# Attention score matmuls issued ahead over alternating PSUM banks, with the V low split and one row's projection fill re-timed

A Trainium2 kernel in raw Bass, reviewed for correctness before it was run.

## The reference

~~~python
import math
import jax, jax.numpy as jnp
from jax import lax
import numpy as np
D_MODEL = 1024
BATCH = 1
SEQ = 1024
DEPTH = 2
N_A_LAYERS = DEPTH // 2
N_B_LAYERS = DEPTH - N_A_LAYERS
CONV_WIDTH = 31
N_HEADS = 8
HEAD_DIM = D_MODEL // N_HEADS // 2
V_DIM = 2 * HEAD_DIM
QK_WIDTH = N_HEADS * 2 * HEAD_DIM
V_WIDTH = N_HEADS * V_DIM
D_FF = -(-(8 * D_MODEL) // (3 * 256)) * 256
Q_BLOCK = 128
EPS = 1e-6
kernel_name = "yoco_conformer_diffattn_alibi"
def rmsnorm(x, g):
    x32 = x.astype(jnp.float32)
    y = x32 * lax.rsqrt(jnp.mean(x32 * x32, axis=-1, keepdims=True) + EPS)
    return (y * g.astype(jnp.float32)).astype(x.dtype)
def layernorm(x, g, b):
    x32 = x.astype(jnp.float32)
    mu = jnp.mean(x32, axis=-1, keepdims=True)
    xc = x32 - mu
    y = xc * lax.rsqrt(jnp.mean(xc * xc, axis=-1, keepdims=True) + EPS)
    return (y * g.astype(jnp.float32) + b.astype(jnp.float32)).astype(x.dtype)
def alibi_slopes():
    return jnp.asarray((2.0 ** (-8.0 * np.arange(1, N_HEADS + 1) / N_HEADS)).astype(np.float32))
def conformer_conv(h, pw1_w, pw1_b, dw_w, dw_b, ln_g, ln_b, pw2_w, pw2_b):
    u = h @ pw1_w + pw1_b
    a, gate = jnp.split(u, 2, axis=-1)
    u = a * jax.nn.sigmoid(gate)
    u = lax.conv_general_dilated(
        u, dw_w[:, None, :].astype(u.dtype), window_strides=(1,),
        padding=((CONV_WIDTH - 1, 0),),
        dimension_numbers=("NWC", "WIO", "NWC"),
        feature_group_count=D_MODEL) + dw_b
    u = jax.nn.silu(layernorm(u, ln_g, ln_b))
    return u @ pw2_w + pw2_b
def diff_attention(h, k, v, w_q, lam_q1, lam_k1, lam_q2, lam_k2, subln_g, w_o, lambda_init):
    B, S, _ = h.shape
    q = (h @ w_q).reshape(B, S, N_HEADS, 2, HEAD_DIM)
    lam = (jnp.exp(jnp.sum(lam_q1.astype(jnp.float32) * lam_k1.astype(jnp.float32)))
           - jnp.exp(jnp.sum(lam_q2.astype(jnp.float32) * lam_k2.astype(jnp.float32)))
           + lambda_init)
    slopes = alibi_slopes()
    scale = HEAD_DIM ** -0.5
    outs = []
    for i in range(S // Q_BLOCK):
        end = (i + 1) * Q_BLOCK
        q_blk = q[:, i * Q_BLOCK:end]
        k_pre = k[:, :end]
        v_pre = v[:, :end]
        s = jnp.einsum("bqhcd,bkhcd->bhcqk", q_blk, k_pre,
                       preferred_element_type=jnp.float32) * scale
        t_pos = i * Q_BLOCK + jnp.arange(Q_BLOCK)
        s_pos = jnp.arange(end)
        dist = (t_pos[:, None] - s_pos[None, :]).astype(jnp.float32)
        bias = jnp.where(dist >= 0, -slopes[:, None, None] * dist, -jnp.inf)
        p = jax.nn.softmax(s + bias[None, :, None], axis=-1)
        attn = p[:, :, 0] - lam * p[:, :, 1]
        outs.append(jnp.einsum("bhqk,bkhe->bqhe", attn.astype(v.dtype), v_pre))
    o = jnp.concatenate(outs, axis=1)
    o = rmsnorm(o, subln_g) * (1.0 - lambda_init)
    return o.reshape(B, S, V_WIDTH) @ w_o
def swiglu(h, w1, w3, w2):
    return (jax.nn.silu(h @ w1) * (h @ w3)) @ w2
def setup_inputs(seed: int = 0) -> dict:
    key = jax.random.key(seed)
    ks = iter(jax.random.split(key, 32))
    f32 = jnp.float32
    def nrm(shape, scale):
        return jax.random.normal(next(ks), shape, f32) * scale
    def gain(shape):
        return 1.0 + nrm(shape, 0.02)
    D = D_MODEL
    return {
        "x": nrm((BATCH, SEQ, D), 1.0),
        "conv_norm_g": gain((N_A_LAYERS, D)),
        "pw1_w": nrm((N_A_LAYERS, D, 2 * D), D ** -0.5),
        "pw1_b": nrm((N_A_LAYERS, 2 * D), 0.02),
        "dw_w": nrm((N_A_LAYERS, CONV_WIDTH, D), CONV_WIDTH ** -0.5),
        "dw_b": nrm((N_A_LAYERS, D), 0.02),
        "conv_ln_g": gain((N_A_LAYERS, D)),
        "conv_ln_b": nrm((N_A_LAYERS, D), 0.02),
        "pw2_w": nrm((N_A_LAYERS, D, D), D ** -0.5),
        "pw2_b": nrm((N_A_LAYERS, D), 0.02),
        "kv_norm_g": gain((D,)),
        "w_k": nrm((D, QK_WIDTH), D ** -0.5),
        "w_v": nrm((D, V_WIDTH), D ** -0.5),
        "attn_norm_g": gain((N_B_LAYERS, D)),
        "w_q": nrm((N_B_LAYERS, D, QK_WIDTH), D ** -0.5),
        "lambda_q1": nrm((N_B_LAYERS, HEAD_DIM), 0.1),
        "lambda_k1": nrm((N_B_LAYERS, HEAD_DIM), 0.1),
        "lambda_q2": nrm((N_B_LAYERS, HEAD_DIM), 0.1),
        "lambda_k2": nrm((N_B_LAYERS, HEAD_DIM), 0.1),
        "subln_g": gain((N_B_LAYERS, V_DIM)),
        "w_o": nrm((N_B_LAYERS, V_WIDTH, D), V_WIDTH ** -0.5),
        "ffn_norm_g": gain((DEPTH, D)),
        "ffn_w1": nrm((DEPTH, D, D_FF), D ** -0.5),
        "ffn_w3": nrm((DEPTH, D, D_FF), D ** -0.5),
        "ffn_w2": nrm((DEPTH, D_FF, D), D_FF ** -0.5),
        "final_norm_g": gain((D,)),
    }
def reference(x, conv_norm_g, pw1_w, pw1_b, dw_w, dw_b, conv_ln_g, conv_ln_b, pw2_w, pw2_b,
              kv_norm_g, w_k, w_v, attn_norm_g, w_q, lambda_q1, lambda_k1, lambda_q2, lambda_k2,
              subln_g, w_o, ffn_norm_g, ffn_w1, ffn_w3, ffn_w2, final_norm_g):
    B, S, _ = x.shape
    k = None
    v = None
    for layer in range(DEPTH):
        if layer < N_A_LAYERS:
            x = x + conformer_conv(rmsnorm(x, conv_norm_g[layer]), pw1_w[layer], pw1_b[layer],
                                   dw_w[layer], dw_b[layer], conv_ln_g[layer], conv_ln_b[layer],
                                   pw2_w[layer], pw2_b[layer])
        else:
            j = layer - N_A_LAYERS
            lambda_init = 0.8 - 0.6 * math.exp(-0.3 * layer)
            x = x + diff_attention(rmsnorm(x, attn_norm_g[j]), k, v, w_q[j],
                                   lambda_q1[j], lambda_k1[j], lambda_q2[j], lambda_k2[j],
                                   subln_g[j], w_o[j], lambda_init)
        x = x + swiglu(rmsnorm(x, ffn_norm_g[layer]), ffn_w1[layer], ffn_w3[layer], ffn_w2[layer])
        if layer == N_A_LAYERS - 1:
            kv_in = rmsnorm(x, kv_norm_g)
            k = (kv_in @ w_k).reshape(B, S, N_HEADS, 2, HEAD_DIM)
            v = (kv_in @ w_v).reshape(B, S, N_HEADS, V_DIM)
    return rmsnorm(x, final_norm_g)
_drawn_inputs = setup_inputs
def setup_inputs(seed=0):
    import zlib
    import numpy as np
    out = dict(_drawn_inputs(seed))
    spreads = {}
    factors = {'conv_norm_g': 3.462,
     'pw1_b': 2.898,
     'conv_ln_g': 2.968,
     'conv_ln_b': 3.198,
     'kv_norm_g': 4.477,
     'attn_norm_g': 6.401,
     'lambda_k2': 4.003,
     'subln_g': 6.205,
     'ffn_norm_g': 2.88,
     'final_norm_g': 2.812}
    for name, (base, spread) in spreads.items():
        noise = np.random.default_rng([zlib.crc32(name.encode()), seed]).standard_normal(out[name].shape)
        drawn = base * np.exp(spread * noise) if base else spread * noise
        out[name] = __import__('jax').numpy.asarray(drawn.astype(out[name].dtype))
    for name, factor in factors.items():
        out[name] = (out[name] * factor).astype(out[name].dtype)
    return out
~~~

## The kernel before

This version passed the check below.

Parts that the change does not touch are left out, as marked.

~~~python
import math
from contextlib import ExitStack
from dataclasses import dataclass
import concourse.bass as bass
from concourse import mybir
F32 = mybir.dt.float32
F32R = mybir.dt.float32r
F16 = mybir.dt.float16
ALU = mybir.AluOpType
ACT = mybir.ActivationFunctionType
AX_X = mybir.AxisListType.X
P = 128
D = 1024
T = 1024
HT = 512
KC = D // P
TB = T // P
F = 2816
FC = F // P
CW = 31
PAD = CW - 1
HEADS = 8
HD = 64
EPS = 1e-6
LAMBDA_INIT = 0.8 - 0.6 * math.exp(-0.3)
QK_SCALE = HD ** -0.5
Q_SHIFT = 2.0 ** -9
MASKED = -65504.0
RING = 4
LA, LB = 0, 1
# ... lines 31 to 79 left out
BEHIND = (5, 4)
AGAIN = PW1 + 2 * KC
# ... lines 82 to 88 left out
TAIL = F1.block0 + F1.blocks()
BLOCKS = TAIL
CHUNKS0 = F1.sizes[0]
UNITS = FC - CHUNKS0
PRODUCTS = 7
ALL_PRODUCTS = PRODUCTS * UNITS
USLOTS = 8
HC = KC // 2
A11, S2, A12, S1, S3, S4, A22 = range(PRODUCTS)
E_Q6, E_11, E_U4, E_22, E_U3, E_12, E_21 = range(1, 8)
READS = 7
UBANKS = (6, 7, 4, 5, 0, 1, 2, 3)
PAIRS = FC // 2
FIRST = (0, PAIRS, 1, PAIRS + 1)
D_11, D_12, D_S2, D_S1, D_S3, D_S4, D_22 = range(PRODUCTS)
STEPS_D = PRODUCTS * PAIRS
DOWN_BANKS = ((2, 3, 6, 7), (4, 5, 0, 1))
def each(*adds):
    return [(n, *add) for n in range(HC) for add in adds]
DOWN_ADDS = (each(("sum", (0, 0))), each(("product", (0, 0))),
             each(("product", "sum")) + each(("sum", (0, 1))), each(("product", (0, 1)), ("product", (1, 1))),
             each(("product", "sum")) + each(("sum", (1, 1))), each(("product", (0, 1))) + each(("sum", (1, 0))),
             each(("product", (1, 0))))
ADD_FROM = 4
T_1, T_2, T_3, T_4 = range(4)
HIDDEN_SUM = {D_22: T_4, D_S3: T_3, D_S2: T_2, D_S1: T_1}
RINGED = {D_12: (0, 1), D_S2: (1, 0), D_S1: (0, 0), D_S4: (0, 1), D_22: (1, 1)}
KEPT = {D_11: (0, 0), D_S2: (1, 1)}
SUMS_OF = {D_S2: 2, D_S1: 1, D_S4: 1}
DRING = 6
SUM_AHEAD = 2
GRING = 8
EARLY = 4
AHEAD = 8
# ... lines 123 to 125 left out
LOAD_STEPS = [d for d in range(STEPS_D) if d // PAIRS != D_S3]
LOAD_SEMS = 8
# ... lines 128 to 132 left out
HIDDEN_LOADS = [d for d in range(STEPS_D) if not from_tiles(d)]
# ... lines 134 to 136 left out
def adds_through(p, n=None):
    before = sum(len(a) for a in DOWN_ADDS[:p])
    if n is None:
        return before + len(DOWN_ADDS[p])
    return before + max(i for i, (m, what, _) in enumerate(DOWN_ADDS[p]) if m == n and what == "product") + 1
def ubank(q):
    return UBANKS[q % len(UBANKS)]
# ... lines 144 to 149 left out
Y_BLOCKS = (4, 5, 6, 7, 0, 1, 2, 3)
PAIRS1 = ((0, LA), (0, LB), (1, LA), (2, LA), (1, LB), (2, LB), (3, LA), (4, LA), (3, LB), (5, LA), (6, LA), (7, LA),
          (6, LB), (7, LB), (5, LB), (4, LB))
RAW_EARLY_PAIR = 2
RAW_ORDER = (12, 13, 14, 15) + tuple(range(12))
RAW_EARLY = 4
RAW_BANKS = (4, 5, 4, 5) + (5, 0, 1) * 4
# ... lines 157 to 160 left out
SHARE = (12, 14, 14, 13, 13, 12, 12, 12)
SHARE_B = 15
TAP_BUFS = 3
LOW_AT = {(0, 9): 4, (0, 12): 5, (2, 15): 6, (4, 2): 10, (4, 8): 11, (4, 12): 12, (4, 16): 13, (5, 4): 14, (5, 9): 15}
GLU_AT = {(0, 5): (0, LB), (0, 18): (1, LA), (1, 14): (2, LA), (2, 12): (1, LB), (3, 15): (4, LA), (4, 7): (3, LB),
          (5, 12): (6, LA), (6, 5): (7, LA), (7, 6): (6, LB), (7, 16): (7, LB)}
JOIN_AT = {(1, 8): 0, (2, 8): 1, (3, 3): 2, (4, 5): 3, (5, 8): 4, (6, 6): 5, (7, 6): 6}
SQUARES_V, SQUARES_G = (3, 5, 7), (2, 4, 6)
# ... lines 169 to 197 left out
ADDED_UP = (SUM_LN_A, SUM_F0A, SUM_LN_B, SUM_F0B, SUM_ATT_A, SUM_ATT_B, SUM_F1)
SUM_MATMULS = (1, 1, 1, 1, 1, 1, 2)
def square(v, k, hf=0):
    return v * KC + k if v < SUM_F1 else v * KC + 2 * k + hf
def sums_through(v, j):
    return sum(SUM_MATMULS[:v]) + j + 1
def adds_for(v):
    return len(SQUARES_V) if v == SUM_LN_A else KC - 1
def squares_added(v, k, hf=0):
    return sum(map(adds_for, ADDED_UP[:ADDED_UP.index(v)])) + (k if v < SUM_F1 else 2 * k - 1 + hf)
Y_TURN_AT = {(D_22, 5): 0, (D_22, 6): 1, (D_22, 7): 2, (D_22, 8): 3}
PARTED = (4, 5)
def y_behind(d):
    return Y_TURN_AT.get((d // PAIRS, d % PAIRS)) if d >= 0 else None
OP_PW1, OP_LN_A, OP_F0A, OP_LN_B, OP_F0B, OP_ATT, OP_F1 = 0, 2, 3, 4, 5, 6, 8
TAPS0 = 16
VEC_BEHIND = 3
LAST_X = 3 * P
BLOCKS_PER_CHUNK = 6
CONV_OPS = on_vector(LB, 0) + 2
JOIN_SLOT = 10
LAST_JOIN_AT, MEAN_AT = KC * BLOCKS_PER_CHUNK + 2, KC * BLOCKS_PER_CHUNK + 5
CENTRE_AT, SUM_AT, ROOT_AT, SCALE_AT, SPLIT_AT = 55, 56, 61, 62, 64
ATT_SPLIT_AT, ATT_ROOT_AT = 4, 14
FILL = [(1, 1, 1, 1), (2, 2, 0, 0), (2, 2, 1, 0), (2, 2, 1, 0), (2, 1, 2, 1), (2, 2, 2, 1), (3, 2, 2, 1), (4, 2, 2, 1)]
LAST_FILL = [(2, 2, 2, 1), (2, 2, 2, 1), (2, 2, 2, 1), (2, 2, 2, 1), (3, 2, 2, 1), (3, 2, 2, 1), (3, 2, 2, 1),
             (5, 2, 2, 2)]
LAST = HEADS - 1
OUT_LEAD = 3
ORDER = [(0, 2, 1, 3, 4, 5)] + [(0, 1, 2, 3, 4, 5)] * (HEADS - 2) + [(0, 2, 4, 1, 3, 5)]
RESULTS = [(n, LA) for n in range(4)] + [(n, LB) for n in range(4)] + [(n, hf) for n in range(4, KC) for hf in (LA, LB)]
STORED = HEADS - 2
OPERAND_AT = {(LAST - 1, 6): ((0, LA), (1, LA), (2, LA)),
              (LAST - 1, 7): ((3, LA), (4, LA), (5, LA), (6, LA)), (LAST, 0): ((0, LB), (1, LB), (2, LB)),
              (LAST, 1): ((3, LB), (4, LB), (5, LB)), (LAST, 3): ((6, LB),), (LAST, 7): ((7, LA),)}
WO_AT = {(LAST - 1, 6): 0, (LAST - 1, 7): 1, (LAST, 0): 2, (LAST, 1): 3}
def projected_through(h, m):
    return 6 * h + ORDER[h].index(m) + 1
def result_at(n, hf):
    return RESULTS.index((n, hf))
def fill_table(h):
    return LAST_FILL if h == LAST else FILL
def unit(h, u):
    if h == LAST:
        return ("r", u // LAST), u % LAST, LAST
    return ("p", h + 1, ORDER[h + 1][u // KC]), u % KC, KC
def units(h, i, part):
    u0 = sum(map(sum, fill_table(h)[:i])) + sum(fill_table(h)[i][:part])
    return range(u0, u0 + fill_table(h)[i][part])
def results_through_row(i):
    return range(sum(map(sum, LAST_FILL[:i + 1])) // LAST)
def wo_split_in(t):
    h, i = t // TB, t % TB
    blocks = [WO_AT[h, i]] if (h, i) in WO_AT else []
    if h == LAST:
        blocks += [RESULTS[j][0] + 4 for j in results_in(i) if RESULTS[j][1]]
    return blocks
def results_in(i):
    return range(len(results_through_row(i - 1)) if i else 0, len(results_through_row(i)))
OUT_UNITS = LAST * 2 * KC
OUT_DONE = sum(map(sum, LAST_FILL))
OPERAND_END = min(2 * KC, len(results_through_row(TB - 1)) + 3)
def row_parts(h, i):
    for part in range(4):
        if part == 1:
            if i == 1 and h:
                yield ("y", h - 1, 1), 0, 1
            if i == 5:
                yield ("y", h, 0), 0, 1
            yield ("w", h, i, 0), 0, 1
        if part == 2 and i < 2:
            yield ("v", h, i), 0, 1
        if part == 3 and i >= 4:
            yield ("w", h, i, 1), 0, 1
        for u in units(h, i, part):
            yield unit(h, u)
    for k, hf in OPERAND_AT.get((h, i), ()):
        yield ("b", k, hf), 0, 1
def through_banks():
    for m in ORDER[0]:
        yield ("p", 0, m), 0, 1
# ... lines 279 to 283 left out
def plan():
    bank, before, idle, holder = {}, {}, [0, 1, 6], {0: None, 1: None, 6: None}
    for key, step, steps in through_banks():
        if key not in bank:
            bank[key] = idle.pop(0)
            before[key] = holder[bank[key]]
            holder[bank[key]] = key
        if step == steps - 1:
            idle.append(bank[key])
    return bank, before
BANK, BEFORE = plan()
OPERAND_TURN = {key[1:]: n for n, key in enumerate(k for k in BANK if k[0] == "b")}
SPLIT_TURN = {key: n for n, key in enumerate(k for k in BANK if k[0] in "wv")}
VECS = {}
# ... lines 298 to 301 left out
NVEC = sum(r for _, r in VECS.values())
DWR = CW * KC // 2
KB = 1024
X_AT = 0
S_AT = 32 * KB
G_AT = S_AT + 64 * KB
RAW_AT = G_AT + 48 * KB
W_AT = RAW_AT + 8 * KB
RSTD_AT = W_AT + 32 * KB
R_AT = RSTD_AT + 4 * KB
SMALL_AT = R_AT + 18 * KB
UP = PAD + HT
def trunk(nc, a, out):
    with ExitStack() as ctx:
# ... lines 316 to 318 left out
        def sem(name):
            return ctx.enter_context(nc.semaphore(name))
# ... lines 321 to 367 left out
        g_dram = nc.dram_tensor("g_dram", (FC, 2, P, HT), F32, kind="Internal").ap()
        t_dram = nc.dram_tensor("t_dram", (4, PAIRS, P, HT), F32, kind="Internal").ap()
# ... lines 370 to 374 left out
        ATl = at("ATl", [P, TB, 2 * P], F32R, G_AT + 8 * KB)
        Qh = at("Qh", [P, T], F32R, G_AT + 16 * KB)
        Ql = at("Ql", [P, T], F32R, G_AT + 20 * KB)
        Kh = at("Kh", [P, T], F32R, G_AT + 24 * KB)
        Kl = at("Kl", [P, T], F32R, G_AT + 28 * KB)
# ... lines 380 to 392 left out
        vS = at("vS", [P, T], F32, R_AT)
        bias = at("bias", [P, T], F16, R_AT + 4 * KB)
        sc0 = at("sc0", [P, 2, T], F32, R_AT + 6 * KB)
        sc1 = at("sc1", [P, T], F32, R_AT + 14 * KB)
# ... lines 397 to 399 left out
        o_dram = nc.dram_tensor("o_dram", (HEADS, P, T), F32, kind="Internal").ap()
# ... lines 401 to 420 left out
        ps = nc.alloc_psum_tensor("ps", [P, 8, HT], F32)
# ... lines 422 to 490 left out
        s_mm = sem("s_mm")
        s_ev = sem("s_ev")
        e_ok = sem("e_ok")
        att_s = sem("att_s")
# ... lines 495 to 552 left out
        block = ctx.enter_context(nc.Block())
        def flat(ap):
            return ap.rearrange("p a b -> p (a b)")
        Q_R, K_R, V_R = range(3)
        SLOT = {Q_R: 0, K_R: 1, V_R: 3}
# ... lines 558 to 595 left out
        def _(sp):
# ... lines 597 to 786 left out
            def store(h):
                sp.wait_ge(o_ev, h + 1)
                sp.dma_start(o_dram[h], flat(orow[:, :, :])).then_inc(o_out, 16)
            def read_back(hf):
                sp.wait_ge(pj_mm, projected_through(LAST, 4 + hf))
# ... lines 792 to 822 left out
        def _(pool):
# ... lines 824 to 878 left out
            def head_bias(h):
                if h:
                    pool.wait_ge(s_ev, 2 * TB * h)
                    pool.wait_ge(bias_ok, 2 * h + 2)
                pool.tensor_scalar(bt, bt, 0.5, 0.0, ALU.mult, ALU.add).then_inc(bias_ok, 1)
# ... lines 884 to 898 left out
        def _(act):
# ... lines 900 to 916 left out
            def root(n, hf, v, j=0, bank=5):
                act.wait_ge(sum_mm, sums_through(v, j))
                act.activation(rstd[:, hf, :], ps[:, bank, :], ACT.Sqrt, bias=eps, scale=1.0 / D).then_inc(std_ok, 1)
            def hi(b):
                if b >= BLOCKS:
# ... lines 922 to 930 left out
                elif b >= F1.block0:
                    act.wait_ge(wo_mm, result_at(KC - 4 + s, LB) + 1 if s else 4 * KC)
                act.activation(flat(ring_hi(b)), flat(raw[b % 2][:, 0:n, :]), ACT.Copy).then_inc(w_hi, 1)
            act.wait_ge(consts, 4)
            act.activation(spare, eps, ACT.Sqrt)
            for t in range(TB):
# ... lines 937 to 939 left out
                act.wait_ge(xss_ok, t + 1)
                act.activation(xrs[:, t:t + 1], xss[:, t:t + 1], ACT.Sqrt, bias=eps, scale=1.0 / D).then_inc(xsd_ok, 1)
                if t == 3:
                    hi(0)
# ... lines 944 to 958 left out
            def gate(n, hf):
# ... lines 960 to 963 left out
                act.activation(tmp[:, q % 2, :], ps[:, 2 * (q % 2), :], ACT.Sigmoid,
                               bias=col("pw1_b", KC + n)).then_inc(sig_ok, 1)
            def pad(n):
                act.wait_ge(u_ok, pair(n, LA) + 1)
# ... lines 968 to 1147 left out
            def att_split(h, r):
# ... lines 1149 to 1152 left out
                else:
                    act.wait_ge(mm, results_through(ATT0 - 1))
                act.activation(flat(Wh[SLOT[r]]), flat(raw[b % 2]), ACT.Copy).then_inc(w_hi, 1)
            def wo_split(n):
                if n > KC:
# ... lines 1158 to 1166 left out
                size = down_size(b)
                act.activation(flat(Wh[n % 4][:, 0:size, :]), flat(raw[b % 2][:, 0:size, :]), ACT.Copy).then_inc(w_hi, 1)
            def split_qk(h, hf):
                cs = slice(hf * HT, (hf + 1) * HT)
                act.wait_ge(pj_ev, max(projected_through(h, hf), projected_through(h, 2 + hf)))
                if h:
                    act.wait_ge(s_mm, 2 * TB * h)
                act.activation(Qh[:, cs], qS[:, cs], ACT.Copy).then_inc(qk_hi, 1)
                act.activation(Kh[:, cs], kS[:, cs], ACT.Copy).then_inc(qk_hi, 1)
            def exps(t, c):
                w = (t % TB + 1) * P
                act.wait_ge(s_ev, 2 * t + c + 1)
                v = (sc1[:, 0:w] if c else sc0[:, t % 2, 0:w])
                m = 2 * (t % 2) + c
                act.activation(v, v, ACT.Exp, bias=negmax[:, m:m + 1], scale=-1.0,
                               accum_out=rowsum[:, m:m + 1]).then_inc(e_ok, 1)
            def v_split(h, n):
                key = "v", h, n
                act.wait_ge(tr_mm, SPLIT_TURN[key] + 1)
                act.activation(flat(Vh[:, 4 * n:4 * n + 4, :]), ps[:, BANK[key], :], ACT.Copy).then_inc(tr_hi, 1)
            def weights_split(h, i, n):
                key = "w", h, i, n
# ... lines 1189 to 1212 left out
            def out_root(h, i0, i1):
                act.wait_ge(osq_ok, TB * h + i1)
                act.activation(oss(h, i0, i1), oss(h, i0, i1), ACT.Sqrt, bias=eps, scale=1.0 / P).then_inc(ostd_ok, 1)
                act.activation(spare, eps, ACT.Exp)
            def operand_high(k, hf):
# ... lines 1218 to 1308 left out
            def up_high(u, j):
# ... lines 1310 to 1319 left out
                src = {A11: raw[0][:, 0:HC, :], A12: raw[0][:, HC:KC, :], A22: raw[1][:, HC:KC, :],
                       S2: s2v[:, :, :]}.get(j, Us[uslot(q)][:, :, :])
                act.activation(flat(Uh[uslot(q)]), flat(src), ACT.Copy).then_inc(u_hi, 1)
            def up_silu(u, j):
                act.wait_ge(u_t, 4 * u + j + 1)
# ... lines 1325 to 1353 left out
            def y_square(t):
# ... lines 1355 to 1358 left out
                act.wait_ge(yss_ok, t + 1)
                act.activation(xrs[:, t:t + 1], yss[:, t:t + 1], ACT.Sqrt, bias=eps, scale=1.0 / D).then_inc(ysd_ok, 1)
            for d in range(STEPS_D):
                p = d // PAIRS
# ... lines 1363 to 1370 left out
                else:
                    step_done(act, d - USLOTS)
                act.activation(flat(Uh[down_slot(d)]), flat(down_weights(d)), ACT.Copy).then_inc(dw_hi, 1)
                if from_tiles(d):
                    act.wait_ge(gt_ok, 4 * (CHUNKS0 // 2))
# ... lines 1376 to 1392 left out
            def y_square_first(t):
# ... lines 1394 to 1397 left out
                act.wait_ge(yfirst_ok, 2 * j + 1)
                act.activation(ybias[:, j:j + 1], yfirst[:, j:j + 1], ACT.Identity, bias=eps,
                               scale=1.0 / D).then_inc(yfirst_ok, 1)
            def y_square_last(t):
# ... lines 1402 to 1406 left out
                act.wait_ge(yfirst_ok, 2 * j + 2)
                act.activation(xrs[:, t:t + 1], yss[:, t:t + 1], ACT.Sqrt, bias=ybias[:, j:j + 1],
                               scale=1.0 / D).then_inc(ysd_ok, 1)
            y_square(2)
# ... lines 1411 to 1418 left out
        def _(dve):
            def lo(b):
# ... lines 1421 to 1423 left out
                dve.wait_ge(w_hi, b + 1)
                dve.tensor_tensor(flat(ring_lo(b)), flat(raw[b % 2][:, 0:n, :]), flat(ring_hi(b)).bitcast(F32),
                                  ALU.subtract).then_inc(w_lo, 1)
            def add_square(v, n, hf=0):
# ... lines 1428 to 1467 left out
            def conv(hf, n, i):
                up = upB if hf else upA
                w, before = on_vector(hf, n), vector_before(hf, n)
                part = parts[hf][n % 2]
                if i == w:
                    dve.wait_ge(conv_s, before + w)
                    dve.tensor_tensor(part, part, ps[:, 7, :], ALU.add).then_inc(conv_s, 1)
                    return
# ... lines 1476 to 1479 left out
                if i == 0:
# ... lines 1481 to 1484 left out
                    if hf or n:
                        dve.wait_ge(conv_s, before)
                    else:
                        dve.wait_ge(s_lo, 2 * KC)
# ... lines 1489 to 1491 left out
                else:
                    dve.wait_ge(conv_s, before + i - 1)
                    last = i == (w - 1) // 2 * 2
                    if last and n >= 2:
# ... lines 1496 to 1696 left out
            def att_lo(h, r):
                b = att_block(h, r)
                dve.wait_ge(w_hi, b + 1)
                dve.tensor_tensor(flat(Wl[SLOT[r]]), flat(raw[b % 2]), flat(Wh[SLOT[r]]).bitcast(F32),
                                  ALU.subtract).then_inc(w_lo, 1)
            def wo_lo(n):
# ... lines 1703 to 1705 left out
                dve.wait_ge(w_hi, b + 1)
                dve.tensor_tensor(flat(Wl[n % 4][:, 0:size, :]), flat(raw[b % 2][:, 0:size, :]),
                                  flat(Wh[n % 4][:, 0:size, :]).bitcast(F32), ALU.subtract).then_inc(w_lo, 1)
            def projected(h, m):
                cs = slice(m % 2 * HT, (m % 2 + 1) * HT)
                dve.wait_ge(pj_mm, projected_through(h, m))
                if m < 4 and h:
                    dve.wait_ge(qk_lo, 4 * h)
                if m < 2:
                    dve.scalar_tensor_tensor(qS[:, cs], ps[:, BANK["p", h, m], :], Q_SHIFT, rstd[:, m % 2, :],
                                             ALU.mult, ALU.mult).then_inc(pj_ev, 1)
                else:
                    dve.tensor_tensor((kS, vS)[m // 2 - 1][:, cs], ps[:, BANK["p", h, m], :], rstd[:, m % 2, :],
                                      ALU.mult).then_inc(pj_ev, 1)
            def qk_low(h, hf):
                cs = slice(hf * HT, (hf + 1) * HT)
                for n, (lo, hi, st) in enumerate(((Ql, Qh, qS), (Kl, Kh, kS))):
                    dve.wait_ge(qk_hi, 4 * h + 2 * hf + n + 1)
                    dve.tensor_tensor(lo[:, cs], st[:, cs], hi[:, cs].bitcast(F32), ALU.subtract).then_inc(qk_lo, 1)
            def score_rows(t, c):
                i = t % TB
                w = (i + 1) * P
                b0 = (TB - 1 - i) * P
                dve.wait_ge(s_mm, 2 * t + c + 1)
                if c and t:
                    dve.wait_ge(a_ok, t)
                m = 2 * (t % 2) + c
                dve.tensor_tensor_reduce(sc1[:, 0:w] if c else sc0[:, t % 2, 0:w],
                                         flat(ps[:, 2 + 2 * c:4 + 2 * c, :])[:, 0:w], bias[:, b0:b0 + w],
                                         -QK_SCALE / Q_SHIFT, 3e38, ALU.add, ALU.min, negmax[:, m:m + 1]).then_inc(s_ev, 1)
            def att_weights(t):
                w = (t % TB + 1) * P
                p0 = sc0[:, t % 2, 0:w]
                m = 2 * (t % 2)
                rr = shares(t // TB, t % TB)
                dve.wait_ge(e_ok, 2 * t + 2)
                dve.reciprocal(rr, rowsum[:, m:m + 2]).then_inc(att_s, 1)
                dve.wait_ge(att_s, 2 * t + 1)
                dve.tensor_scalar(rlam, rowsum[:, m:m + 1], rr[:, 1:2], neg_lam, ALU.mult, ALU.mult).then_inc(att_s, 1)
                dve.wait_ge(att_s, 2 * t + 2)
                dve.scalar_tensor_tensor(p0, sc1[:, 0:w], rlam, p0, ALU.mult, ALU.add).then_inc(a_ok, 1)
            def v_low(h, n):
                key = "v", h, n
                dve.wait_ge(tr_hi, SPLIT_TURN[key] + 1)
                dve.tensor_tensor(flat(Vl[:, 4 * n:4 * n + 4, :]), ps[:, BANK[key], :],
                                  flat(Vh[:, 4 * n:4 * n + 4, :]).bitcast(F32), ALU.subtract).then_inc(tr_ev, 1)
            def weights_low(h, i, n):
                key = "w", h, i, n
                j0 = 4 * n
                nj = min(4, i + 1 - j0)
                qs = slice((i % 2) * P, (i % 2 + 1) * P)
                dve.wait_ge(tr_hi, SPLIT_TURN[key] + 1)
                dve.tensor_tensor(ATl[:, j0:j0 + nj, qs],
                                  ps[:, BANK[key], 0:nj * P].rearrange("p (j q) -> p j q", q=P),
                                  ATh[:, j0:j0 + nj, qs].bitcast(F32), ALU.subtract).then_inc(tr_ev, 1)
            def out_norm(h, i0, i1, turn):
                o = orow[:, i0:i1, :]
# ... lines 1763 to 1773 left out
                                         Sh[:, hf, k, :].bitcast(F32), ALU.mult, ALU.subtract).then_inc(o_lo, 1)
            def add_out(j):
                n, hf = RESULTS[j] if j < 2 * KC else ((j - 2 * KC) // 2, j % 2)
                dve.wait_ge(wo_mm, j + 1)
                if j >= 2 * KC:
                    dve.wait_ge(wo_ev, result_at(n, hf) + 1)
                dve.tensor_tensor(X(n, hf), by_block(ps[:, wo_bank(j), :]), X(n, hf), ALU.add).then_inc(wo_ev, 1)
            def evacuate(h, i, part):
                for u in units(h, i, part):
                    key, step, steps = unit(h, u)
                    if step == steps - 1:
                        if key[0] == "r":
                            add_out(key[1])
                        else:
                            projected(key[1], key[2])
            def row(h, i):
                t, last = TB * h + i, h == LAST
                att_weights(t)
                if i < TB - 1:
                    score_rows(t + 1, 0)
                    score_rows(t + 1, 1)
                for n in wo_split_in(t - 1):
                    wo_lo(n)
                if i == 0 and not last:
                    att_lo(h + 1, K_R)
                if i == (2 if h == LAST - 1 else 4) and not last:
                    att_lo(h + 1, V_R)
                if i == 6 and h < LAST - 1:
                    att_lo(h + 2, Q_R)
                if i == 3 and h:
                    out_norm(h - 1, 4 if last else 0, TB, h if last else h - 1)
                if i == 6 and h >= LAST - 1:
                    out_norm(h, 0, 4, h if h == LAST - 1 else h + 1)
                evacuate(h, i, 0)
                weights_low(h, i, 0)
                evacuate(h, i, 1)
                if i < 2:
                    v_low(h, i)
                if i == TB - 1 and not last:
                    qk_low(h + 1, 0)
                evacuate(h, i, 2)
                if i >= 4:
                    weights_low(h, i, 1)
                evacuate(h, i, 3)
                for k, hf in OPERAND_AT.get((h, i), ()):
                    operand_low_part(k, hf)
                if i == TB - 1 and not last:
                    qk_low(h + 1, 1)
                    dve.wait_ge(bias_ok, 2 * (h + 1) + 4)
                    score_rows(t + 1, 0)
                    score_rows(t + 1, 1)
            for turn, m in enumerate(ORDER[0][:4]):
                if turn == 2:
                    recip(5, LB)
                    dve.wait_ge(rstd_ok, 6)
                    att_lo(0, V_R)
                projected(0, m)
            qk_low(0, 0)
            qk_low(0, 1)
# ... lines 1833 to 1891 left out
            def up_low(u, j):
                q = PRODUCTS * u + j
                r = uslot(q)
                src = {A11: raw[0][:, 0:HC, :], A12: raw[0][:, HC:KC, :], A22: raw[1][:, HC:KC, :],
                       S2: s2v[:, :, :]}.get(j, Us[r][:, :, :])
                dve.wait_ge(u_hi, q + 1)
                dve.tensor_tensor(flat(Ul[r]), flat(src), flat(Uh[r]).bitcast(F32), ALU.subtract).then_inc(u_lo, 1)
            def up_slot(u, j):
                q = PRODUCTS * u + j
# ... lines 1901 to 1990 left out
            def down_low(d):
                dve.wait_ge(dw_hi, d + 1)
                dve.tensor_tensor(flat(Ul[down_slot(d)]), flat(down_weights(d)), flat(Uh[down_slot(d)]).bitcast(F32),
                                  ALU.subtract).then_inc(dw_lo, 1)
                dve.wait_ge(dg_hi, d + 1)
# ... lines 1996 to 2041 left out
            def down_adds(p, i0, i1):
                done = adds_through(p - 1) if p else 0
                for i in range(i0, min(i1, len(DOWN_ADDS[p]))):
                    n, what, to = DOWN_ADDS[p][i]
                    if what == "product":
                        dve.wait_ge(d_res, HC * p + n + 1)
                    if p == D_11:
                        dve.wait_ge(p1_ok, UNITS + n + 1)
                    if done + i >= HC:
                        dve.wait_ge(dx_ok, done + i - HC + 1)
                    src = ps[:, DOWN_BANKS[p % 2][n], :] if what == "product" else usum[:, n, :]
                    if to == "sum":
                        dve.tensor_tensor(usum[:, n, :], src, usum[:, n, :], ALU.add).then_inc(dx_ok, 1)
# ... lines 2055 to 2057 left out
            def y_row(t):
                dve.wait_ge(ysd_ok, t + 1)
                dve.reciprocal(xrs[:, t:t + 1], xrs[:, t:t + 1]).then_inc(yrs_ok, 1)
                dve.wait_ge(yrs_ok, t + 1)
                b0 = turn_bank(t)
                dve.scalar_tensor_tensor(yout[t][:, :], flat(ps[:, b0:b0 + 2, :]), xrs[:, t:t + 1],
                                         grow[:, :], ALU.mult, ALU.mult).then_inc(y_ok, 1)
            for d in range(EARLY, STEPS_D):
# ... lines 2066 to 2085 left out
        def _(pe):
# ... lines 2087 to 2098 left out
            for k in range(KC):
                if k >= 5:
                    pe.wait_ge(vec_ev, k - 4)
                transpose(ps[:, k, LAST_X:LAST_X + P], xn[:, 3, k * P:(k + 1) * P]).then_inc(xn_t, 1)
            def product(dst, lh, ll, rh, rl, start, stop):
                pe.matmul(dst, ll, rh, start=start, stop=False)
                pe.matmul(dst, lh, rl, start=False, stop=False)
                return pe.matmul(dst, lh, rh, start=False, stop=stop)
            def dense(b, bank, src_h, src_l, chunks, free, value, ready=None):
# ... lines 2108 to 2110 left out
                for k in range(chunks):
                    if ready is not None:
                        ready(k)
                    ins = product(ps[:, bank, :], Wh[s][:, k, :], Wl[s][:, k, :], src_h[:, k, :], src_l[:, k, :],
                                  k == 0, k == chunks - 1)
                ins.then_inc(mm, 1)
# ... lines 2117 to 2284 left out
            def project(h, m, k0, k1, turn=None):
                slot, hf = SLOT[m // 2], m % 2
                key = "p", h, m
                if k0 == 0:
                    pe.wait_ge(w_lo, att_block(h, m // 2) + 1)
                    bank_free(key)
                for k in range(k0, k1):
                    if turn is not None:
                        pe.wait_ge(s_lo, (OP_ATT + hf) * KC + k + 1)
                    ins = product(ps[:, BANK[key], :], Wh[slot][:, k, :], Wl[slot][:, k, :], Sh[:, hf, k, :],
                                  Sl[:, hf, k, :], k == 0, k == KC - 1)
                if k1 == KC:
                    ins.then_inc(pj_mm, 1)
            def scores(t):
                h, i = t // TB, t % TB
                qs = slice(i * P, (i + 1) * P)
                if i in (0, 4):
                    pe.wait_ge(qk_lo, 4 * h + 2 + i // 2)
                for n0 in range(0, (i + 1) * P, HT):
                    n1 = min((i + 1) * P, n0 + HT)
                    for c in range(2):
                        cp = slice(c * HD, (c + 1) * HD)
                        if t and n0 == 0:
                            pe.wait_ge(s_ev, 2 * t - 1 + c)
                        ins = product(ps[:, 2 + 2 * c + n0 // HT, 0:n1 - n0], Qh[cp, qs], Ql[cp, qs],
                                      Kh[cp, n0:n1], Kl[cp, n0:n1], True, True)
                        if n1 == (i + 1) * P:
                            ins.then_inc(s_mm, 1)
            def v_turn(h, n):
                key = "v", h, n
                pe.wait_ge(pj_ev, projected_through(h, 4 + n))
                bank_free(key)
                for j in range(4):
                    ins = transpose(ps[:, BANK[key], j * P:(j + 1) * P], vS[:, (4 * n + j) * P:(4 * n + j + 1) * P])
                ins.then_inc(tr_mm, 1)
            def weights_turn(h, i, n):
                key = "w", h, i, n
                t = TB * h + i
                pe.wait_ge(a_ok, t + 1)
                bank_free(key)
                for j in range(4 * n, min(4 * n + 4, i + 1)):
                    ins = transpose(ps[:, BANK[key], (j - 4 * n) * P:(j - 4 * n + 1) * P],
                                    sc0[:, t % 2, j * P:(j + 1) * P])
                ins.then_inc(tr_mm, 1)
            def values(h, pair):
                i = 2 * pair + 1
# ... lines 2331 to 2336 left out
                for j in range(i + 1):
                    c0 = P if j == i else 0
                    ins = product(ps[:, 7, q0 + c0:q0 + 2 * P], Vh[:, j, :], Vl[:, j, :],
                                  ATh[:, j, c0:2 * P], ATl[:, j, c0:2 * P], j == 0, j == i)
                ins.then_inc(pv_mm, 1)
# ... lines 2342 to 2359 left out
            def out_free(j):
                if ("r", j) in BANK:
                    bank_free(("r", j))
                elif j < 2 * KC and ("r", j - 4) in BANK:
                    pe.wait_ge(s_ev, 2 * HEADS * TB)
                else:
                    pe.wait_ge(wo_ev, j - 3)
            def out_product(u):
# ... lines 2368 to 2372 left out
                pe.wait_ge(o_lo, OPERAND_TURN[k, hf] + 1)
                ins = product(ps[:, wo_bank(j), :], Wh[n % 4][:, k, :], Wl[n % 4][:, k, :], Sh[:, hf, k, :],
                              Sl[:, hf, k, :], k == 0, k == LAST - 1)
                if k == LAST - 1:
                    ins.then_inc(wo_mm, 1)
            def out_last(j):
                n, hf = (j - 2 * KC) // 2, j % 2
                k = LAST
                pe.wait_ge(w_lo, WO0 + KC + 1)
                pe.wait_ge(o_lo, OPERAND_TURN[k, hf] + 1)
                out_free(j)
                product(ps[:, wo_bank(j), :], Wh[0][:, n, :], Wl[0][:, n, :], Sh[:, hf, k, :], Sl[:, hf, k, :],
                        True, True).then_inc(wo_mm, 1)
            def fill(h, i, part):
                for u in units(h, i, part):
                    key, k, _ = unit(h, u)
                    if key[0] == "r":
                        out_product(u)
                    else:
                        project(key[1], key[2], k, k + 1)
            def row(h, i):
                t = TB * h + i
                if 0 < i < TB - 1:
                    scores(t + 1)
                fill(h, i, 0)
                if i == 0 and h:
                    values(h - 1, 3)
                if i == 0:
                    scores(t + 1)
                if i in (2, 4, 6):
                    values(h, i // 2 - 1)
                if i == 1 and h:
                    out_turn(h - 1, 1)
                if i == 5:
                    out_turn(h, 0)
                weights_turn(h, i, 0)
                fill(h, i, 1)
                if i < 2:
                    v_turn(h, i)
                fill(h, i, 2)
                if i >= 4:
                    weights_turn(h, i, 1)
                fill(h, i, 3)
                for k, hf in OPERAND_AT.get((h, i), ()):
                    operand_turn(k, hf)
                if i == TB - 1 and h < LAST:
                    scores(t + 1)
            for turn, m in enumerate(ORDER[0]):
                if turn == 2:
                    sum_up(SUM_ATT_B)
                project(0, m, 0, KC, turn if turn < 4 else None)
                if turn == 4:
                    scores(0)
            for h in range(HEADS):
                for i in range(TB):
                    row(h, i)
            for u in range(OUT_DONE, OUT_UNITS):
                if u == OUT_DONE + 3:
                    values(LAST, 3)
                if u == OUT_DONE + 6:
                    out_turn(LAST, 1)
                if u == OPERAND_END * LAST:
                    operand_turn(LAST, LB)
                out_product(u)
            if OPERAND_END == 2 * KC:
                operand_turn(LAST, LB)
            for j in range(2 * KC, 2 * KC + 2 * OUT_LEAD):
                out_last(j)
            def out_beside(k):
                if k + OUT_LEAD < KC:
                    for hf in F1.halves:
                        out_last(2 * KC + 2 * (k + OUT_LEAD) + hf)
            def beside_f1(i):
                if i == 1:
                    for hf in F1.halves:
# ... lines 2448 to 2460 left out
            def up_product(u, j):
# ... lines 2462 to 2477 left out
                for k in range(HC):
                    ins = product(ps[:, ubank(q), :], Uh[r][:, k, :], Ul[r][:, k, :], h[:, k, :], l[:, k, :], k == 0,
                                  k == HC - 1)
                ins.then_inc(up_mm, 1)
# ... lines 2482 to 2508 left out
            for d in range(STEPS_D):
# ... lines 2510 to 2513 left out
                for n in range(HC):
                    bank = DOWN_BANKS[p % 2][n]
                    if k == 0:
                        down_free(p, n)
                    ins = product(ps[:, bank, :], Uh[r][:, n, :], Ul[r][:, n, :], Dh[d % GRING][:, :],
                                  Dl[d % GRING][:, :], k == 0, k == PAIRS - 1)
                    if k == PAIRS - 1:
# ... lines 2521 to 2533 left out
_INS = ["x", "conv_norm_g", "pw1_w", "pw1_b", "dw_w", "dw_b", "conv_ln_g", "conv_ln_b", "pw2_w", "pw2_b", "kv_norm_g",
        "w_k", "w_v", "attn_norm_g", "w_q", "lambda_q1", "lambda_k1", "lambda_q2", "lambda_k2", "subln_g", "w_o",
        "ffn_norm_g", "ffn_w1", "ffn_w3", "ffn_w2", "final_norm_g"]
def kernel(**inputs):
# ... lines 2538 to 2543 left out
    for name in _INS:
        v = _np.ascontiguousarray(inputs[name])
        arrays[f"in_{name}_dram"] = v
        args[name] = nc.dram_tensor(f"in_{name}_dram", v.shape, _mybir.dt.from_np(v.dtype), kind="ExternalInput").ap()
    out = nc.dram_tensor("out_0_dram", (1, T, D), F32, kind="ExternalOutput").ap()
# ... lines 2549 to 2552 left out
~~~

## The change

Rows 0 to 3 of each head need only one PSUM bank per component, so their scores can alternate between the two banks of each pair. The tensor engine then issues rows 0 and 1, and rows 2 and 3, back to back, and for rows 1 to 3 waits for the reader two rows earlier instead of the row just before. Row 5's fill is rebalanced between its parts. The vector engine's low split of the second half of V moves to the start of row 2, after that row's scores, so that it no longer delays the softmax chain.

~~~diff
--- before.py
+++ after.py
@@ -218,9 +218,9 @@
 JOIN_SLOT = 10
 LAST_JOIN_AT, MEAN_AT = KC * BLOCKS_PER_CHUNK + 2, KC * BLOCKS_PER_CHUNK + 5
 CENTRE_AT, SUM_AT, ROOT_AT, SCALE_AT, SPLIT_AT = 55, 56, 61, 62, 64
 ATT_SPLIT_AT, ATT_ROOT_AT = 4, 14
-FILL = [(1, 1, 1, 1), (2, 2, 0, 0), (2, 2, 1, 0), (2, 2, 1, 0), (2, 1, 2, 1), (2, 2, 2, 1), (3, 2, 2, 1), (4, 2, 2, 1)]
+FILL = [(1, 1, 1, 1), (2, 2, 0, 0), (2, 2, 1, 0), (2, 2, 1, 0), (2, 1, 2, 1), (3, 2, 1, 1), (3, 2, 2, 1), (4, 2, 2, 1)]
 LAST_FILL = [(2, 2, 2, 1), (2, 2, 2, 1), (2, 2, 2, 1), (2, 2, 2, 1), (3, 2, 2, 1), (3, 2, 2, 1), (3, 2, 2, 1),
              (5, 2, 2, 2)]
 LAST = HEADS - 1
 OUT_LEAD = 3
@@ -253,8 +253,13 @@
         blocks += [RESULTS[j][0] + 4 for j in results_in(i) if RESULTS[j][1]]
     return blocks
 def results_in(i):
     return range(len(results_through_row(i - 1)) if i else 0, len(results_through_row(i)))
+SCORES_AT = {1: 2, 3: 1, 4: 1, 5: 1, 6: 1, 7: 2}
+def score_bank(t, c):
+    return 2 + 2 * c + (t % TB in (1, 3))
+def score_before(t):
+    return t - 2 if t % TB in (1, 2, 3) else t - 1
 OUT_UNITS = LAST * 2 * KC
 OUT_DONE = sum(map(sum, LAST_FILL))
 OPERAND_END = min(2 * KC, len(results_through_row(TB - 1)) + 3)
 def row_parts(h, i):
@@ -1730,9 +1735,9 @@
                 if c and t:
                     dve.wait_ge(a_ok, t)
                 m = 2 * (t % 2) + c
                 dve.tensor_tensor_reduce(sc1[:, 0:w] if c else sc0[:, t % 2, 0:w],
-                                         flat(ps[:, 2 + 2 * c:4 + 2 * c, :])[:, 0:w], bias[:, b0:b0 + w],
+                                         flat(ps[:, score_bank(t, c):4 + 2 * c, :])[:, 0:w], bias[:, b0:b0 + w],
                                          -QK_SCALE / Q_SHIFT, 3e38, ALU.add, ALU.min, negmax[:, m:m + 1]).then_inc(s_ev, 1)
             def att_weights(t):
                 w = (t % TB + 1) * P
                 p0 = sc0[:, t % 2, 0:w]
@@ -1791,8 +1796,10 @@
                 att_weights(t)
                 if i < TB - 1:
                     score_rows(t + 1, 0)
                     score_rows(t + 1, 1)
+                if i == 2:
+                    v_low(h, 1)
                 for n in wo_split_in(t - 1):
                     wo_lo(n)
                 if i == 0 and not last:
                     att_lo(h + 1, K_R)
@@ -1806,10 +1813,10 @@
                     out_norm(h, 0, 4, h if h == LAST - 1 else h + 1)
                 evacuate(h, i, 0)
                 weights_low(h, i, 0)
                 evacuate(h, i, 1)
-                if i < 2:
-                    v_low(h, i)
+                if i == 0:
+                    v_low(h, 0)
                 if i == TB - 1 and not last:
                     qk_low(h + 1, 0)
                 evacuate(h, i, 2)
                 if i >= 4:
@@ -2303,11 +2310,12 @@
                 for n0 in range(0, (i + 1) * P, HT):
                     n1 = min((i + 1) * P, n0 + HT)
                     for c in range(2):
                         cp = slice(c * HD, (c + 1) * HD)
-                        if t and n0 == 0:
-                            pe.wait_ge(s_ev, 2 * t - 1 + c)
-                        ins = product(ps[:, 2 + 2 * c + n0 // HT, 0:n1 - n0], Qh[cp, qs], Ql[cp, qs],
+                        before = score_before(t)
+                        if before >= 0 and n0 == 0:
+                            pe.wait_ge(s_ev, 2 * before + c + 1)
+                        ins = product(ps[:, score_bank(t, c) + n0 // HT, 0:n1 - n0], Qh[cp, qs], Ql[cp, qs],
                                       Kh[cp, n0:n1], Kl[cp, n0:n1], True, True)
                         if n1 == (i + 1) * P:
                             ins.then_inc(s_mm, 1)
             def v_turn(h, n):
@@ -2391,15 +2399,14 @@
                     else:
                         project(key[1], key[2], k, k + 1)
             def row(h, i):
                 t = TB * h + i
-                if 0 < i < TB - 1:
-                    scores(t + 1)
+                if i < TB - 1:
+                    for n in range(SCORES_AT.get(i, 0)):
+                        scores(t + 1 + n)
                 fill(h, i, 0)
                 if i == 0 and h:
                     values(h - 1, 3)
-                if i == 0:
-                    scores(t + 1)
                 if i in (2, 4, 6):
                     values(h, i // 2 - 1)
                 if i == 1 and h:
                     out_turn(h - 1, 1)
@@ -2415,15 +2422,17 @@
                 fill(h, i, 3)
                 for k, hf in OPERAND_AT.get((h, i), ()):
                     operand_turn(k, hf)
                 if i == TB - 1 and h < LAST:
-                    scores(t + 1)
+                    for n in range(SCORES_AT[i]):
+                        scores(t + 1 + n)
             for turn, m in enumerate(ORDER[0]):
                 if turn == 2:
                     sum_up(SUM_ATT_B)
                 project(0, m, 0, KC, turn if turn < 4 else None)
                 if turn == 4:
                     scores(0)
+                    scores(1)
             for h in range(HEADS):
                 for i in range(TB):
                     row(h, i)
             for u in range(OUT_DONE, OUT_UNITS):
~~~

## The check

The check is the build for the chip, then a run in the instruction-level simulator with its race detector on. The run must end, and the outputs must be finite and agree with the reference within bounds. The ways it can end:

A. it passes
B. a data race: two accesses to the same memory (SBUF, PSUM or DRAM) that nothing orders, a PSUM bank conflict among them
C. a semaphore race: a wait that different increments can meet, or an increment or clear that is not ordered with a wait and can change what the wait sees
D. deadlock or hang: instructions wait on each other for ever, whether the build finds the cycle, the simulator stops, or the run times out
E. NaN or inf turns up in an output or on the way
F. wrong values: finite, but they differ from the reference by more than the check allows
G. a read of memory that was never written or still holds another tile's data, or an access out of bounds
H. the build refuses the kernel: no space, an operand or instruction that the hardware rules do not allow, or a check of the builder such as low-precision accumulation
I. the chip stops the program with an error

## The review, before the run

**Score banks.** `score_bank` puts rows 0 and 2 in banks 2/4 and rows 1 and 3 in banks 3/5. Rows 4 to 7 use both banks of each pair.
- Row 1 waits for the previous head's row 7, row 2 for row 0, and row 3 for row 1. Each is the last reader of its bank.
- Row 4 waits for row 3. `s_ev` rises in order, so row 2's bank is covered too.
- `2 * before + c + 1` is exactly the count after `score_rows(before, c)`.
- The vector engine reads `ps[:, score_bank(t, c):4 + 2 * c, :]` cut to `0:w`. For rows 1 and 3 this is one bank, with w ≤ 512. Safe.

**First use of banks 3 and 5.** `scores(1)` has no `s_ev` wait. `scores(0)` has already waited for `qk_lo`, which the vector engine raises after `recip(5, LB)` and the first four `projected` calls. The earlier sum in bank 5 has therefore been consumed. Safe.

**Issue order.** `SCORES_AT` gives rows 2,3 at row 1, then 4, 5, 6, 7 at rows 3 to 6, and the next head's 0,1 at row 7. Every row is issued once and in order, so the `s_mm` counts hold. Row 1 needs only the first half of Q and K, which row 0's `qk_lo` wait covers. `split_qk` still waits for `2 * TB * h`. Safe.

**FILL.** Row 5 still sums to 7, and the head to 48. Unit 24 still starts in part 0 and nothing finishes in that row, so the bank plan is unchanged. Safe.

**The moved `v_low(h, 1)`.** The `tr_ev` order is still w(h,1,0), v(h,1), w(h,2,0), so the counts agree. What remains is when its bank is needed again.
- For heads below LAST, row 1 has fill (2,2,0,0) and no operand turns. The V bank is next taken by w(h,3,0), after the vector engine's row 2. Safe.
- The last head differs: its row 1 ends with operand turns.

**Last head, traced through `plan()`.** Call the idle list on entering row 0 [p,q,r].
- Row 0: r0 takes p, w takes q, v takes r, and r0 ends at unit 6, giving [q,r,p]. Three operand turns rotate it back to [q,r,p].
- Row 1: r1 takes q, and y(6,1) takes r, giving [p,r]. w(7,1,0) takes p, giving [r,p]. v(7,1) takes r, giving [p,r]. r1 ends at unit 13, giving [p,r,q].
- `(LAST, 1): ((3, LB), (4, LB), (5, LB))` then runs. (3,LB) takes p and (4,LB) takes r, so `BEFORE` for b(4,LB) is v(7,1).

The tensor engine's operand turn (4,LB), at the end of row 1, must therefore wait until `v_low(7, 1)` has read that bank. With 14 splits per head, v(7,1) has turn 101, so the wait is for `tr_ev` of 102.

The vector engine ends row 1 with `for k, hf in OPERAND_AT.get((h, i), ()): operand_low_part(k, hf)`. For (4,LB) this needs the scalar engine's high half, which needs the same tensor-engine turn. `if i == 2: v_low(h, 1)` comes only in the next row. `tr_ev` stays at 101, and all three engines wait in a cycle.

Before the change, `if i < 2: v_low(h, i)` ran in row 1 ahead of the operand loop, so the cycle did not exist.

The bodies of `bank_free`, `operand_turn` and the start of `operand_low_part` are not shown. However, the bank cannot be safely overwritten without the first wait, and the low half cannot be computed without the second. If `bank_free` waited only for the scalar engine's read, the result would be a race instead.

**Numerics.** Same products and same order; nothing new.

**Least trust:** `v_low(h, 1)` in row 2 against the operand turns at the end of row 1 in the last head.

A 4%, B 3%, C 1%, D 89%, E 0.5%, F 1%, G 0.5%, H 0.5%, I 0.5%

Forecast: D

## The result

The version deadlocked.

~~~text
DeadlockException: Deadlock detected!
simulate(): machine quiescent with 22 timeline(s) still parked — deadlock:
  core 0 I-19048: parked on DeviceAcquire { device: Engine { engine: PE, component: WAIT_STAGE }, role: OTHER, parts: DeviceParts { mask: 65535, mode: 0 } }
  core 0 I-19048: parked on SemWait { wait: SyncWait { sync_type: semaphore, id: 170, ant_name: Some("tr_ev"), wait_mode: sem_ge_imm, wait_value: Some(102), wait_reg: None }, receive_overhead_ns: 29 }
  core 0 I-19049: parked on DeviceAcquire { device: Engine { engine: PE, component: WAIT_STAGE }, role: OTHER, parts: DeviceParts { mask: 65535, mode: 0 } }
  core 0 I-19050: parked on DeviceAcquire { device: Engine { engine: PE, component: WAIT_STAGE }, role: OTHER, parts: DeviceParts { mask: 65535, mode: 0 } }
  core 0 I-19051: parked on DeviceAcquire { device: Engine { engine: PE, component: WAIT_STAGE }, role: OTHER, parts: DeviceParts { mask: 65535, mode: 0 } }
  core 0 I-19053: parked on DeviceAcquire { device: Engine { engine: PE, component: WAIT_STAGE }, role: OTHER, parts: DeviceParts { mask: 65535, mode: 0 } }
  core 0 I-23189: parked on SemWait { wait: SyncWait { sync_type: semaphore, id: 96, ant_name: Some("barrier_Pool_Activation_PE_DVE_SP_gather"), wait_mode: sem_ge_imm, wait_value: Some(4), wait_reg: None }, receive_overhead_ns: 8 }
  core 0 I-23350: parked on DeviceAcquire { device: Engine { engine: DVE, component: WAIT_STAGE }, role: OTHER, parts: DeviceParts { mask: 65535, mode: 0 } }
  core 0 I-4427: parked on SemWait { wait: SyncWait { sync_type: semaphore, id: 184, ant_name: Some("o_tr"), wait_mode: sem_ge_imm, wait_value: Some(12), wait_reg: None }, receive_overhead_ns: 8 }
  core 0 I-4429: parked on DeviceAcquire { device: Engine { engine: Activation, component: WAIT_STAGE }, role: OTHER, parts: DeviceParts { mask: 65535, mode: 0 } }
  core 0 I-4431: parked on DeviceAcquire { device: Engine { engine: Activation, component: WAIT_STAGE }, role: OTHER, parts: DeviceParts { mask: 65535, mode: 0 } }
  core 0 I-680: parked on SemWait { wait: SyncWait { sync_type: semaphore, id: 126, ant_name: Some("w_lo"), wait_mode: sem_ge_imm, wait_value: Some(200), wait_reg: None }, receive_overhead_ns: 0 }
  core 0 I-8718: parked on SemWait { wait: SyncWait { sync_type: semaphore, id: 185, ant_name: Some("o_hi"), wait_mode: sem_ge_imm, wait_value: Some(12), wait_reg: None }, receive_overhead_ns: 7 }
  core 0 I-8720: parked on DeviceAcquire { device: Engine { engine: DVE, component: WAIT_STAGE }, role: OTHER, parts: DeviceParts { mask: 65535, mode: 0 } }
[cut]
~~~

## The repair

A later version passed the same check. Against the failing version:

~~~diff
--- before.py
+++ after.py
@@ -1791,37 +1791,37 @@
                             add_out(key[1])
                         else:
                             projected(key[1], key[2])
             def row(h, i):
                 t, last = TB * h + i, h == LAST
                 att_weights(t)
                 if i < TB - 1:
                     score_rows(t + 1, 0)
                     score_rows(t + 1, 1)
-                if i == 2:
+                if i == 2 and not last:
                     v_low(h, 1)
                 for n in wo_split_in(t - 1):
                     wo_lo(n)
                 if i == 0 and not last:
                     att_lo(h + 1, K_R)
                 if i == (2 if h == LAST - 1 else 4) and not last:
                     att_lo(h + 1, V_R)
                 if i == 6 and h < LAST - 1:
                     att_lo(h + 2, Q_R)
                 if i == 3 and h:
                     out_norm(h - 1, 4 if last else 0, TB, h if last else h - 1)
                 if i == 6 and h >= LAST - 1:
                     out_norm(h, 0, 4, h if h == LAST - 1 else h + 1)
                 evacuate(h, i, 0)
                 weights_low(h, i, 0)
                 evacuate(h, i, 1)
-                if i == 0:
-                    v_low(h, 0)
+                if i == 0 or i == 1 and last:
+                    v_low(h, i)
                 if i == TB - 1 and not last:
                     qk_low(h + 1, 0)
                 evacuate(h, i, 2)
                 if i >= 4:
                     weights_low(h, i, 1)
                 evacuate(h, i, 3)
                 for k, hf in OPERAND_AT.get((h, i), ()):
                     operand_low_part(k, hf)
                 if i == TB - 1 and not last:
~~~

## Which parts matter

Each of these was run through the same check:

- only the part of the repair at lines 1800 to 1800 (from `if i == 2:`) of the failing version: deadlocked, as before
- only the part of the repair at lines 1817 to 1818 (from `if i == 0:`) of the failing version: failed with a data race ("PsumBankConflict: PSUM bank conflict (core 0): PE WRITE(ps) and the earlier DVE READ(ps) both use PSUM bank 1, partitions 0-31, and nothing orders them: the earlier instruction is DVE instruction #1562 and engine PE is only synchronized with DVE instructions through #1557. Two engines may not access one 2048-byte PSUM bank within the same 32-partition quadrant at the same time, reads included and whether or not their bytes overlap (here partitions 0-127 on DVE and 0-127 on PE): the bank is one single-ported RAM per partition and the hardware does not arb")

## Why

**The fault.** The change moves the low split of the second half of V out of row 1 and into row 2, for every head:

`if i == 2:` / `v_low(h, 1)`

At the old place only `if i == 0:` / `v_low(h, 0)` remains, so row 1 has no V low split. The last head differs from the others because its row 1 ends with operand turns, `(LAST, 1): ((3, LB), (4, LB), (5, LB))`.

**Who holds the bank.** Following `plan()` through the last head, with three banks p, q, r idle on entry to row 0:
- Row 0 leaves the list [q,r,p].
- In row 1, r1 takes q, y(6,1) takes and returns r, w(7,1,0) takes and returns p, and v(7,1) takes and returns r. r1 then ends, giving [p,r,q].
- Operand turn (3,LB) takes p and (4,LB) takes r. The previous holder of (4,LB)'s bank is therefore v(7,1).

**Code order and the cycle.**
- Tensor engine, end of row 1: operand turn (4,LB) needs v(7,1)'s bank. Each head makes 14 splits, so the last head starts at 98, and w(7,0,0), v(7,0), w(7,1,0), v(7,1) are turns 98 to 101. The wait is for `tr_ev` 102.
- Scalar engine: it waits for that turn. `OPERAND_AT` gives 3 + 4 + 3 turns before (LAST, 1), so (4,LB) is the twelfth, which matches the parked wait on `o_tr` 12.
- Vector engine, end of row 1: `operand_low_part(k, hf)` for (4,LB) needs the scalar engine's high half, which matches the parked wait on `o_hi` 12.
- Vector engine, row 2: `v_low(7, 1)`, the only increment that can take `tr_ev` from 101 to 102, stands after that wait.

The tensor engine waits for the vector engine, the vector engine for the scalar engine, and the scalar engine for the tensor engine. The other parked entries shown are consistent with instructions queued at these waits, or with waits downstream of them.

**The repair.** `if i == 2 and not last:` keeps the late split away from the last head. `if i == 0 or i == 1 and last:` / `v_low(h, i)` puts it back in the last head's row 1, ahead of the operand loop. Together they restore the order, so this is a cure and not a silenced check.

Both parts are needed, as the runs show:
- Line 1800 alone still deadlocks. The last head then never performs `v_low(7, 1)`, so `tr_ev` cannot reach 102 there.
- Lines 1817 to 1818 alone break the cycle but perform that split twice in the last head. The run fails with a PSUM bank conflict on bank 1. The second split reads a bank that has since been handed on, and its extra `tr_ev` increment lets later waits pass one split early. Which of the two produced the reported pair is not settled.

**Not involved.** The alternating score banks, `SCORES_AT`, `score_before` and the rebalanced `FILL` row are the same in the version that passed. The late split for the other heads also stays.

**Not settled.** The bodies of `bank_free` and `operand_turn`, and the start of `operand_low_part`, are not printed. Their waits are inferred from the semaphore names and counts, which agree with the tool on all three engines.

## On a chip

Yes: it would hang on a chip too, since three engines wait on semaphore values that only instructions behind those waits can raise. This rests on the order of the code and on the Trainium skill's "Debugging Trainium Hangs", which lists an unsatisfiable set of semaphore waits as a cause of hangs; it was not run on a chip.

## The review in hindsight

The review was right, in the letter and in the place. The deciding step was to treat the last head apart from the others ("The last head differs: its row 1 ends with operand turns") and to run `plan()` by hand until it gave the bank's previous holder: "so `BEFORE` for b(4,LB) is v(7,1)".

It then put a number on the wait, "the wait is for `tr_ev` of 102", and the tool printed exactly that. Its three-engine cycle agrees with the parked waits on `o_tr` 12 and `o_hi` 12. It also judged the late split safe for the heads below LAST, and the version that passed keeps it there.

It said that the bodies of `bank_free` and `operand_turn` were not shown, argued which waits they must hold, and kept a small chance for a race. No real flaw stands out.

## What to carry to other kernels

When a step that frees a buffer is moved later in one engine's stream, list every wait which that engine meets between the old place and the new one, and check whether any of them depends on the buffer being free. Do this separately for the first and last trips of the loop, where extra work may sit between the two places, as the operand turns did here. A move must both remove the step from the old place and add it at the new one on each trip: with only one half of this repair the step was missing and the run still deadlocked, and with only the other half it ran twice and raced.
